# A change to a kernel

A Trainium2 kernel in Tile. Each change is traced through the code before it is run; then its result is given, and at the end why.

## The inputs

From the reference program:

~~~python
D_MODEL = 2048
BATCH = 1
SEQ = 512
DEPTH = 1
CHUNK = 64
Q_BLOCK = 128
SB_HEAD_DIM = 64
SB_WIDTH = D_MODEL // 2
SB_HEADS = SB_WIDTH // SB_HEAD_DIM
CONV_GROUP_DIM = 64
CONV_WIDTH = D_MODEL // 4
CONV_GROUPS = CONV_WIDTH // CONV_GROUP_DIM
CONV_KERNEL = 31
SG_HEAD_DIM = 128
SG_WIDTH = D_MODEL // 4
SG_HEADS = SG_WIDTH // SG_HEAD_DIM
SG_CHUNK = 128
D_MIX = SB_WIDTH + CONV_WIDTH + SG_WIDTH
D_IN_PROJ = 3 * SB_WIDTH + 2 * CONV_WIDTH + 2 * SG_WIDTH
D_FF = ((8 * D_MODEL // 3 + 255) // 256) * 256
FFN_CONV_KERNEL = 3
EPS = 1e-6
kernel_name = 'hybrid_sb_conformer_sgmlp_block'
_first_inputs = setup_inputs
_narrow_inputs = setup_inputs
~~~

The reference program's inputs, by name, type and shape:

~~~text
x: float32 [1, 512, 2048]
mix_norm: float32 [1, 2048]
w_in: float32 [1, 2048, 5120]
conv_w: float32 [1, 31, 512]
conv_b: float32 [1, 512]
conv_ln_g: float32 [1, 512]
conv_ln_b: float32 [1, 512]
sg_v_norm: float32 [1, 512]
sg_w: float32 [1, 4, 128, 128]
sg_b: float32 [1, 4, 128]
merge_norm: float32 [1, 2048]
w_out: float32 [1, 2048, 2048]
ffn_norm: float32 [1, 2048]
w_gate: float32 [1, 2048, 5632]
w_up: float32 [1, 2048, 5632]
ffn_conv_w: float32 [1, 3, 5632]
ffn_conv_b: float32 [1, 5632]
w_down: float32 [1, 5632, 2048]
final_norm: float32 [2048]
~~~

## The kernel

This version passes the check below.

~~~python
import math
from contextlib import ExitStack
import concourse.bass as bass
import concourse.tile as tile
from concourse import mybir
from concourse.masks import make_identity
from concourse._compat import with_exitstack
F32 = mybir.dt.float32
F32R = mybir.dt.float32r
AF = mybir.ActivationFunctionType
ALU = mybir.AluOpType
P = 128
S = 512
D = 2048
KT = D // P
NT = S // P
DFF = 5632
NF = DFF // P
SBW = 1024
O_K, O_V, O_CV, O_SG = 1024, 2048, 3072, 4096
CVW = 512
SGW = 512
TAPS = 31
EPS = 1e-6
SLACK = 1.0
GELU_C = math.sqrt(2.0 / math.pi)
class Issue:
    RATE = {"scalar": (0.2, 0.00083), "vector": (0.12, 0.00104), "gpsimd": (0.15, 0.0012)}
    OPS = {
        ("vector", "tensor_copy"): 0.00052, ("vector", "reciprocal"): 0.0064,
        ("gpsimd", "tensor_tensor"): 0.0024, ("scalar", "copy"): 0.00083,
    }
    def __init__(self, tc):
        nc = tc.nc
        self.tc = tc
        self.now = self.clock = 0.0
        self.free = {"scalar": 0.0, "vector": 0.0, "gpsimd": 0.0}
        self.tasks = []
        self.seq = 0
        self.scalar = _Engine(self, nc.scalar, "scalar")
        self.vector = _Engine(self, nc.vector, "vector")
        self.gpsimd = _Engine(self, nc.gpsimd, "gpsimd")
    def spawn(self, gen, delay=0.0):
        self.seq += 1
        self.tasks.append([self.now + delay, self.seq, gen])
    def _step(self, t):
        self.now = t[0]
        try:
            d = next(t[2])
            t[0] = self.now + max(d, 0.05)
        except StopIteration:
            self.tasks.remove(t)
        self.now = self.clock
    def pe(self, us):
        self.clock += us
        self.now = self.now + us
    def tick(self):
        self.now = self.clock
        while self.tasks:
            t = min(self.tasks, key=lambda t: (t[0], t[1]))
            if t[0] > self.clock:
                return
            self._step(t)
    def need(self, cond):
        while not cond():
            t = min(self.tasks, key=lambda t: (t[0], t[1]))
            self.clock = max(self.clock, t[0])
            self._step(t)
class _Engine:
    def __init__(self, issue, eng, name):
        self.issue, self.eng, self.name = issue, eng, name
    def __getattr__(self, op):
        f = getattr(self.eng, op)
        def call(*a, **k):
            out = k["out"] if "out" in k else a[0]
            n = 1
            for d in out.shape[1:]:
                n *= d
            fix, per = Issue.RATE[self.name]
            per = Issue.OPS.get((self.name, op), per)
            i = self.issue
            i.free[self.name] = max(i.free[self.name], i.now) + fix + per * n
            ins = f(*a, **k)
            if self.name == "scalar":
                i.tc.keep_in_program_order(ins)
            return i.free[self.name] - i.now + 0.1
        return call
@with_exitstack
def trunk_kernel(
    ctx: ExitStack,
    tc: tile.TileContext,
    x, mix_norm, w_in, conv_w, conv_b, conv_ln_g, conv_ln_b, sg_v_norm, sg_w, sg_b,
    merge_norm, w_out, ffn_norm, w_gate, w_up, ffn_conv_w, ffn_conv_b, w_down, final_norm,
    out,
):
    nc = tc.nc
    x, out = x[0], out[0]
    w_in, w_out, w_gate, w_up, w_down = w_in[0], w_out[0], w_gate[0], w_up[0], w_down[0]
    iss = Issue(tc)
    act_, vec, pool = iss.scalar, iss.vector, iss.gpsimd
    const = ctx.enter_context(tc.tile_pool(name="const", bufs=1))
    up_stage, mix_stage, gating_stage = ExitStack(), ExitStack(), ExitStack()
    act = up_stage.enter_context(tc.tile_pool(name="act", bufs=32))
    wp = mix_stage.enter_context(tc.tile_pool(name="wp", bufs=3))
    sb = gating_stage.enter_context(tc.tile_pool(name="sb", bufs=1))
    dram = ctx.enter_context(tc.tile_pool(name="dram", bufs=1, space=bass.MemoryType.DRAM))
    psum = ctx.enter_context(tc.tile_pool(name="psum", bufs=1, space=bass.MemoryType.PSUM))
    NS2K = 39
    def s2k(name, dt=F32):
        return sb.tile([P, S], dt, tag="s2k", bufs=NS2K, name=name)
    def mm(name):
        return psum.tile([P, S], F32, tag="mm", bufs=4, name=name)
    def zz(name):
        return psum.tile([P, S], F32, tag="zz", bufs=4, name=name)
    zfree = [4]
    def zget(name):
        while zfree[0] == 0:
            yield 0.3
        zfree[0] -= 1
        return zz(name)
    def zput():
        zfree[0] += 1
    def act_tile(name):
        return act.tile([P, S], F32R, tag="act", name=name)
    def matmul(o, lhsT, rhs, start, stop, f32=False):
        n = 1
        for d in rhs.shape[1:]:
            n *= d
        iss.pe(max(0.00042 * n * (4 if f32 else 1), 0.43 if f32 else 0.109))
        return nc.tensor.matmul(o, lhsT=lhsT, rhs=rhs, start=start, stop=stop, skip_group_check=True)
    def transpose(o, in_, identity):
        iss.pe(0.107)
        nc.tensor.transpose(out=o, in_=in_, identity=identity)
    def exp_ln_table():
        iss.free["scalar"] = max(iss.free["scalar"], iss.now) + 2.6
        tc.keep_in_program_order(nc.scalar.preload_act_table_set("natural_log_exp_and_others"))
    exp_ln_table()
    ident = const.tile([P, P], F32, name="ident")
    make_identity(nc, ident)
    rows_m = const.tile([16, P], F32, name="rows_m")
    nc.scalar.dma_start(out=rows_m, in_=mix_norm[0].rearrange("(k p) -> k p", p=P))
    def columns(rows, n, name):
        ps = zz(f"ps_{name}")
        transpose(ps[:, 0:n], rows, ident[0:n, 0:n])
        t = const.tile([P, n], F32, name=name)
        vec.tensor_copy(t, ps[:, 0:n])
        return t
    cols_m = columns(rows_m, 16, "cols_m")
    def gcol(i):
        return cols_m[:, i : i + 1] if i < 16 else cols_a[:, i - 16 : i - 15]
    ones_f = const.tile([P, P], F32, name="ones_f")
    pool.memset(ones_f, 1.0)
    neghalf = const.tile([P, 1], F32, name="neghalf")
    pool.memset(neghalf, -0.5)
    eps_t = const.tile([P, 1], F32, name="eps_t")
    pool.memset(eps_t, EPS)
    def wcols(src, c0, n=KT):
        return [(src, 4 * q, 4, c0, 256) for q in range(n // 4)]
    SB_KT = list(range(8))
    OUT_ORDER = list(range(8, 12)) + SB_KT + list(range(12, 16))
    plan = []
    for half in range(2):
        plan += wcols(w_in, O_CV + 256 * half) + wcols(w_in, O_CV + CVW + 256 * half)
    for g in range(4):
        for o in (O_V, 0, O_K):
            plan += wcols(w_in, o + 256 * g)
    for i in (2, 3, 0, 1):
        plan += wcols(w_in, O_SG + 256 * i)
    for nb in range(4):
        plan += [(w_out, OUT_ORDER[2 * i], 2, nb * S, S) for i in range(KT // 2)]
    NG = NF // 4
    last_plan = len(plan)
    raws, halves = {}, {}
    wpos = [0]
    def w_load(i):
        if i < len(plan):
            src, k0, nk, c0, ncol = plan[i]
            raws[i] = wp.tile([P, nk, ncol], F32, tag="raw", bufs=3, name="w_raw")
            nc.sync.dma_start(
                out=raws[i],
                in_=src[k0 * P : (k0 + nk) * P, c0 : c0 + ncol].rearrange("(k p) c -> p k c", p=P),
            )
    def split(hi, lo, src, hi_eng=None, lo_eng=None):
        if hi_eng is None:
            act_.copy(hi, src)
        else:
            hi_eng.tensor_copy(hi, src)
        return (lo_eng or vec).tensor_tensor(out=lo, in0=src, in1=hi.bitcast(F32), op=ALU.subtract)
    def w_split(j):
        i, s = divmod(j, 2)
        if i >= len(plan):
            return
        nk, ncol = plan[i][2] // 2, plan[i][4]
        hi = wp.tile([P, nk, ncol], F32R, tag="whi", bufs=4, name="w_hi")
        lo = wp.tile([P, nk, ncol], F32R, tag="wlo", bufs=4, name="w_lo")
        iss.now -= 1.5
        split(hi, lo, raws[i][:, s * nk : (s + 1) * nk, :])
        iss.now += 1.5
        halves[j] = (hi, lo)
        if s == 1:
            del raws[i]
            w_load(i + 3)
    def w_next():
        j = wpos[0]
        wpos[0] += 1
        return halves.pop(j)
    def w_ahead():
        if wpos[0] + 2 < 2 * last_plan:
            w_split(wpos[0] + 2)
    def mm3(o, lh, ll, rh, rl, first, last):
        matmul(o, lh, rh, first, False)
        matmul(o, lh, rl, False, False)
        return matmul(o, ll, rh, False, last)
    def proj_t(h, hook=None):
        banks = [mm("pt") for _ in range(2)]
        for kt in range(KT):
            kk = kt % 2
            if kk == 0:
                hi, lo = w_next()
            for m in range(2):
                cs = slice(m * P, (m + 1) * P)
                mm3(banks[m], hi[:, kk, cs], lo[:, kk, cs], h[kt][0], h[kt][1], kt == 0, kt == KT - 1)
                if m == 0:
                    iss.tick()
            if kk == 0:
                w_ahead()
            if hook:
                hook(kt)
            iss.tick()
        return banks
    def proj_n(h):
        banks = [mm("pn") for _ in range(2)]
        for kt in range(KT):
            kk = kt % 2
            if kk == 0:
                hi, lo = w_next()
            for tt in range(NT):
                ts_ = slice(tt * P, (tt + 1) * P)
                half = (tt % 2) * 256
                mm3(
                    banks[tt // 2][:, half : half + 256],
                    h[kt][0][:, ts_], h[kt][1][:, ts_], hi[:, kk, :], lo[:, kk, :],
                    kt == 0 and tt % 2 == 0, kt == KT - 1,
                )
                if tt == 1:
                    iss.tick()
            if kk == 0:
                w_ahead()
            iss.tick()
        return banks
    def rows_by_weight(banks, lhs, first, last, tick=True):
        hi, lo = w_next()
        for tt in range(NT):
            ts_ = slice(tt * P, (tt + 1) * P)
            end = mm3(banks[tt], lhs[0][:, ts_], lhs[1][:, ts_], hi[:, 0, :], lo[:, 0, :], first, last)
            if tt == 1:
                w_ahead()
                iss.tick()
        iss.tick()
        return end
    def rstd_cols(out_, in_, n):
        pool.tensor_scalar(out=out_, in0=in_, scalar1=1.0 / n, scalar2=EPS, op0=ALU.mult, op1=ALU.add)
        return pool.tensor_tensor(out=out_, in0=out_, in1=neghalf.to_broadcast(list(out_.shape)), op=ALU.pow)
    def rstd_wide(out_, ms):
        act_.activation(out_, ms, AF.Ln, bias=eps_t)
        yield act_.activation(out_, out_, AF.Exp, scale=-0.5)
        t = s2k("newton")
        yield pool.tensor_tensor(out=t, in0=out_, in1=out_, op=ALU.mult)
        w = vec.scalar_tensor_tensor(out=t, in0=ms, scalar=EPS, in1=t, op0=ALU.add, op1=ALU.mult)
        yield w
        zput()
        pool.tensor_scalar(out=t, in0=t, scalar1=-0.5, scalar2=1.5, op0=ALU.mult, op1=ALU.add)
        yield pool.tensor_tensor(out=out_, in0=out_, in1=t, op=ALU.mult)
    def pool_copy(out_, in_):
        return pool.tensor_scalar(out=out_, in0=in_, scalar1=1.0, scalar2=0.0, op0=ALU.mult, op1=ALU.add)
    def token_stats(name, junk_tile):
        ssq = const.tile([P, NT, 4], F32, name=f"ssq_{name}")
        rs = const.tile([P, NT], F32, name=f"rstd_{name}")
        def add(tt, b, src):
            act_.activation(junk_tile(), src, AF.Square, accum_out=ssq[:, tt, b : b + 1])
            return ssq[:, tt, b : b + 1]
        def finish_(tt):
            acc = ssq[:, tt, :]
            pool.tensor_tensor(out=acc[:, 0:2], in0=acc[:, 0:2], in1=acc[:, 2:4], op=ALU.add)
            pool.tensor_tensor(out=acc[:, 0:1], in0=acc[:, 0:1], in1=acc[:, 1:2], op=ALU.add)
            rstd_cols(rs[:, tt : tt + 1], acc[:, 0:1], D)
        return rs, add, finish_
    def token_row(rs, name):
        ps = zz("ps_row")
        for tt in range(NT):
            dg = const.tile([P, P], F32, tag="diag", bufs=2, name="diag")
            pool.tensor_scalar(
                out=dg, in0=ident, scalar1=rs[:, tt : tt + 1], scalar2=0.0, op0=ALU.mult, op1=ALU.add
            )
            matmul(ps[:, tt * P : (tt + 1) * P], ones_f, dg, True, True, f32=True)
        r = const.tile([P, S], F32, name=f"row_{name}")
        vec.tensor_copy(r, ps)
        return r
    def load_transposed(parts_, b, tag_fn, g0):
        res = []
        for c in range(4):
            ps = tag_fn("ps_tr")
            for tt in range(NT):
                transpose(ps[:, tt * P : (tt + 1) * P], parts_[tt][:, c * P : (c + 1) * P], ident)
            hi, lo = act_tile("hT_hi"), act_tile("hT_lo")
            g = gcol(g0 + 4 * b + c)
            act_.activation(hi, ps, AF.Copy, scale=g)
            vec.scalar_tensor_tensor(
                out=lo, in0=ps, scalar=g, in1=hi.bitcast(F32), op0=ALU.mult, op1=ALU.subtract
            )
            res.append((hi, lo))
        return res
    xblk = []
    for b in range(4):
        xblk.append([s2k(f"x_{b}_{tt}") for tt in range(NT)])
        for tt in range(NT):
            nc.sync.dma_start(out=xblk[b][tt], in_=x[tt * P : (tt + 1) * P, b * S : (b + 1) * S])
        if b < 3:
            w_load(b)
    rows_a = const.tile([48, P], F32, name="rows_a")
    for i, v in enumerate((merge_norm, ffn_norm)):
        nc.sync.dma_start(out=rows_a[16 * i : 16 * i + 16, :], in_=v[0].rearrange("(k p) -> k p", p=P))
    for i, v in enumerate((conv_b, conv_ln_g, conv_ln_b, sg_v_norm)):
        nc.sync.dma_start(out=rows_a[32 + 4 * i : 36 + 4 * i, :], in_=v[0].rearrange("(k p) -> k p", p=P))
    rows_c = const.tile([TAPS * 4, P], F32, name="rows_c")
    nc.sync.dma_start(out=rows_c, in_=conv_w[0].rearrange("k (c p) -> (k c) p", p=P))
    rows_f = [const.tile([2 * NF, P], F32, name=f"rows_f{i}") for i in range(2)]
    nc.sync.dma_start(out=rows_f[0], in_=ffn_conv_w[0, 0:2].rearrange("k (c p) -> (k c) p", p=P))
    nc.sync.dma_start(out=rows_f[1][0:NF, :], in_=ffn_conv_w[0, 2].rearrange("(c p) -> c p", p=P))
    nc.sync.dma_start(out=rows_f[1][NF : 2 * NF, :], in_=ffn_conv_b[0].rearrange("(c p) -> c p", p=P))
    sgb = const.tile([P, SGW], F32, name="sgb")
    nc.sync.dma_start(out=sgb, in_=sg_b[0].rearrange("h i -> (h i)").partition_broadcast(P))
    hT = load_transposed(xblk[0], 0, zz, 0)
    for j in range(3):
        w_split(j)
    def next_x(kt):
        if kt % 4 == 1 and kt < 12:
            hT.extend(load_transposed(xblk[kt // 4 + 1], kt // 4 + 1, zz, 0))
    cols_a, cols_c, cols_f = None, None, None
    def gains(kt):
        nonlocal cols_a, cols_c, cols_f
        if kt == 0:
            cols_a = columns(rows_a, 48, "cols_a")
            cols_c = columns(rows_c, TAPS * 4, "cols_c")
            cols_f = [columns(rows_f[i], 2 * NF, f"cols_f{i}") for i in range(2)]
    ones128 = const.tile([P, P], F32R, name="ones128")
    pool.tensor_scalar(out=ones128, in0=ones_f, scalar1=1.0 / 128, scalar2=0.0, op0=ALU.mult, op1=ALU.add)
    o64 = s2k("o64")[:, 0:P]
    pool.memset(o64, 0.0)
    pool.memset(o64[0:64, 0:64], 1.0 / 64)
    pool.memset(o64[64:128, 64:128], 1.0 / 64)
    ones64 = const.tile([P, P], F32R, name="ones64")
    pool_copy(ones64, o64)
    tri_f = s2k("tri_f")[:, 0:P]
    pool.memset(tri_f, -1.0)
    nc.gpsimd.affine_select(
        out=tri_f, in_=tri_f, pattern=[[-1, P]], base=0, channel_multiplier=1,
        compare_op=ALU.is_ge, fill=0.0,
    )
    tri = const.tile([P, P], F32R, name="tri")
    pool_copy(tri, tri_f)
    mask_f = s2k("mask_f")[:, 0 : 3 * P]
    pool.memset(mask_f, 0.0)
    nc.gpsimd.affine_select(
        out=mask_f[:, 0 : 2 * P].rearrange("p (n c) -> p n c", n=2),
        in_=mask_f[:, 0 : 2 * P].rearrange("p (n c) -> p n c", n=2),
        pattern=[[0, 2], [1, P]], base=0, channel_multiplier=-1, compare_op=ALU.is_gt, fill=-1e30,
    )
    mask = const.tile([P, 3 * P], F32R, name="mask")
    pool_copy(mask, mask_f)
    ident_r = const.tile([P, P], F32R, name="ident_r")
    pool_copy(ident_r, ident)
    negones = const.tile([P, P], F32R, name="negones")
    pool.tensor_scalar(out=negones, in0=ones_f, scalar1=-1.0, scalar2=0.0, op0=ALU.mult, op1=ALU.add)
    rstd1, add1, fin1 = token_stats("x", lambda: s2k("junk"))
    row1 = [None]
    def stats_x():
        for tt in range(NT):
            for b in range(4):
                add1(tt, b, xblk[b][tt])
                yield 0.7
            fin1(tt)
        yield 2.0
        row1[0] = token_row(rstd1, "x")
    iss.spawn(stats_x())
    Yn = [None] * KT
    def col_sum(o, ones, t):
        hi, lo = s2k("cs_hi", F32R), s2k("cs_lo", F32R)
        yield split(hi, lo, t, hi_eng=vec) + SLACK
        matmul(o, ones, hi, True, False)
        matmul(o, ones, lo, False, True)
        yield 0.2
    def finish(kt, Y, ones):
        sq = s2k("sq")
        yield act_.activation(sq, Y, AF.Square)
        ss = yield from zget("ss")
        yield from col_sum(ss, ones, sq)
        yield from rstd_wide(sq, ss)
        yn = s2k("Yn")
        yield vec.scalar_tensor_tensor(
            out=yn, in0=Y, scalar=gcol(16 + kt), in1=sq, op0=ALU.mult, op1=ALU.mult
        )
        Yn[kt] = yn
    def conv_tile(ct, h):
        acc = s2k("cv_acc")
        def tap(k):
            return cols_c[:, 4 * k + ct : 4 * k + ct + 1]
        yield vec.tensor_scalar(
            out=acc, in0=h, scalar1=tap(TAPS - 1), scalar2=gcol(48 + ct), op0=ALU.mult, op1=ALU.add
        )
        for k in range(TAPS - 2, -1, -1):
            sh = TAPS - 1 - k
            yield vec.scalar_tensor_tensor(
                out=acc[:, sh:S], in0=h[:, 0 : S - sh], scalar=tap(k), in1=acc[:, sh:S], op0=ALU.mult, op1=ALU.add
            )
        return acc
    def conv_norm(acc):
        mu = yield from zget("mu")
        yield from col_sum(mu, ones64, acc)
        w = vec.tensor_tensor(out=acc, in0=acc, in1=mu, op=ALU.subtract)
        yield w
        zput()
        sq = s2k("cv_sq")
        yield act_.activation(sq, acc, AF.Square)
        var = yield from zget("var")
        yield from col_sum(var, ones64, sq)
        yield from rstd_wide(sq, var)
        yield pool.tensor_tensor(out=acc, in0=acc, in1=sq, op=ALU.mult)
    conv_in, conv_out = [], []
    def conv_worker():
        for ct in range(4):
            while len(conv_in) <= ct:
                yield 1.0
            acc = yield from conv_tile(ct, conv_in[ct])
            yield from conv_norm(acc)
            conv_out.append(acc)
        for ct in range(4):
            w = act_.activation(
                conv_out[ct], conv_out[ct], AF.Silu, bias=gcol(56 + ct), scale=gcol(52 + ct)
            )
        exp_ln_table()
        yield w
        for ct in range(4):
            yield from finish(8 + ct, conv_out[ct], ones64)
    def glu(a, s):
        for m in range(2):
            w = act_.activation(s[m], s[m], AF.Sigmoid)
        exp_ln_table()
        yield w
        for m in range(2):
            yield pool.tensor_tensor(out=a[m], in0=a[m], in1=s[m], op=ALU.mult)
            conv_in.append(a[m])
    iss.spawn(conv_worker())
    def by_row(banks, name):
        res = [s2k(name) for _ in banks]
        for m, t in enumerate(res):
            w = vec.tensor_tensor(out=t, in0=banks[m], in1=row1[0], op=ALU.mult)
        return res, w
    for half in range(2):
        banks = proj_t(hT, next_x if half == 0 else None)
        if half == 0:
            gains(0)
            iss.need(lambda: row1[0] is not None)
        a_sb, _ = by_row(banks, "cv_a")
        g_sb, w = by_row(proj_t(hT), "cv_g")
        iss.spawn(glu(a_sb, g_sb), w)
    def evac_v(banks):
        tiles = []
        for tt in range(NT):
            vf = sb.tile([P, 256], F32, tag="vf", bufs=2, name="vf")
            src = banks[tt // 2][:, (tt % 2) * 256 : (tt % 2) * 256 + 256]
            act_.activation(vf, src, AF.Copy, scale=rstd1[:, tt : tt + 1])
            v = sb.tile([P, 4, 2, 64], F32R, tag="v", bufs=8, name="v")
            vfr = vf.rearrange("p (h d) -> p h d", h=4)
            act_.copy(v[:, :, 0, :], vfr)
            vec.tensor_tensor(out=v[:, :, 1, :], in0=vfr, in1=v[:, :, 0, :].bitcast(F32), op=ALU.subtract)
            tiles.append(v)
        return tiles
    HALF = [(slice(0, 64), slice(64, 128)), (slice(64, 128), slice(0, 64))]
    heads_in = []
    def stack_q(f, i):
        a, b = HALF[i]
        qt = s2k("qt", F32R)
        yield act_.copy(qt[a, :], f[a, :])
        yield vec.tensor_tensor(out=qt[b, :], in0=f[a, :], in1=qt[a, :].bitcast(F32), op=ALU.subtract)
        return qt
    def stack_k(f, i):
        a, b = HALF[i]
        k1, k2 = s2k("k1", F32R), s2k("k2", F32R)
        yield act_.copy(k1[a, :], f[a, :])
        pool_copy(k1[b, :], k1[a, :].bitcast(F32))
        yield vec.tensor_tensor(out=k2[a, :], in0=f[a, :], in1=k1[a, :].bitcast(F32), op=ALU.subtract)
        yield pool_copy(k2[b, :], k2[a, :].bitcast(F32)) + SLACK
        return k1, k2
    def stack_group(qf, kf, v):
        for hl in range(4):
            q = yield from stack_q(qf[hl // 2], hl % 2)
            k = yield from stack_k(kf[hl // 2], hl % 2)
            heads_in.append((q, k, v))
            while len(heads_in) > started[0] + 1:
                yield 1.0
    started, merged = [0], [0]
    SEGS = {"C": ((3, 0, 256), (2, 256, 256)), "B": ((1, 0, 128),), "A": ((0, 0, 0),)}
    REAL = {"C": slice(128, 512), "B": slice(0, 384), "A": slice(0, 512)}
    class Head:
        pass
    def scores(hd, bank):
        z = hd.z[bank] = yield from zget("z_" + bank)
        for n, (j, c, t0) in enumerate(SEGS[bank]):
            ks = slice(j * P, (j + 1) * P)
            o = z[:, c : c + S - t0]
            matmul(o, hd.k[0][:, ks], hd.q[:, t0:S], n == 0, False)
            matmul(o, hd.k[1][:, ks], hd.q[:, t0:S], False, False)
        c = REAL[bank].start
        matmul(z[:, c : c + 256], ident_r, mask[:, 0:256] if bank == "C" else mask[:, 128:384], False, False)
    def add_later(hd, bank, e):
        if bank == "C":
            o, prev, real = e[:, 384:512], e[:, 128:256], slice(256, 512)
        else:
            o, prev, real = e[:, 128:384], hd.sp["C"][:, 256:512], slice(0, 384)
        yield vec.tensor_tensor(out=o, in0=o, in1=prev, op=ALU.add)
        sh, sl = s2k("lt_hi", F32R), s2k("lt_lo", F32R)
        yield split(sh[:, real], sl[:, real], e[:, real]) + SLACK
        hd.later = (sh, sl)
        hd.summed.append(bank)
    def bank_chain(hd, bank):
        yield from scores(hd, bank)
        z, segs, real = hd.z[bank], SEGS[bank], REAL[bank]
        yield 0.2
        e = s2k("e")
        act_.activation(e[:, real], z[:, real], AF.Abs)
        act_.activation(e[:, real], e[:, real], AF.Exp, scale=-1.0)
        yield act_.activation(e[:, real], e[:, real], AF.Ln, bias=1.0)
        yield vec.scalar_tensor_tensor(
            out=e[:, real], in0=z[:, real], scalar=0.0, in1=e[:, real], op0=ALU.max, op1=ALU.add
        )
        sh, sl = s2k("sp_hi", F32R), s2k("sp_lo", F32R)
        if bank == "C":
            pool.memset(sh[:, 0:P].bitcast(F32), 0.0)
            pool.memset(sl[:, 0:P].bitcast(F32), 0.0)
        yield act_.copy(sh[:, real], e[:, real])
        w = vec.tensor_tensor(out=sl[:, real], in0=e[:, real], in1=sh[:, real].bitcast(F32), op=ALU.subtract)
        yield w + SLACK
        while len(hd.summed) < "CBA".index(bank):
            yield 0.3
        for part in (sh, sl):
            for j, c, t0 in segs:
                w = S - t0
                matmul(z[:, c : c + w], tri, part[:, c : c + w], False, False)
        c, w, c0 = {"C": (256, 256, 0), "B": (128, 256, 256), "A": (128, 384, 0)}[bank]
        for part in (sh, sl) if bank == "C" else hd.later:
            matmul(z[:, c : c + w], negones, part[:, c0 : c0 + w], False, False)
        hd.sp[bank] = e
        if bank != "A":
            iss.spawn(add_later(hd, bank, e))
        yield 0.2
        wt = s2k("w")
        hd.exps += 1
        w = act_.activation(wt[:, real], z[:, real], AF.Exp)
        yield w
        zput()
        wh, wl = s2k("wt_hi", F32R), s2k("wt_lo", F32R)
        if bank == "C":
            pool.memset(wh[:, 0:P].bitcast(F32), 0.0)
            pool.memset(wl[:, 0:P].bitcast(F32), 0.0)
        yield split(wh[:, real], wl[:, real], wt[:, real], hi_eng=vec) + SLACK
        if bank == "C":
            hd.av = yield from zget("av")
        while hd.av is None:
            yield 0.3
        for pi, part in enumerate((wh, wl)):
            for n, (j, c, t0) in enumerate(segs):
                matmul(
                    hd.av[:, t0:S], hd.v[j][:, hd.h % 4].rearrange("p a d -> p (a d)"), part[:, c : c + S - t0],
                    bank == "C" and n == 0 and pi == 0, False,
                )
        hd.done += 1
    ypairs = {}
    def merge_av(hd):
        while hd.done < 3:
            yield 0.3
        if hd.h % 2 == 0:
            ypairs[hd.h // 2] = s2k("ypair")
        y = ypairs[hd.h // 2]
        a, b = HALF[hd.h % 2]
        yield 0.2
        yield act_.copy(y[a, :], hd.av[b, :])
        w = vec.tensor_tensor(out=y[a, :], in0=y[a, :], in1=hd.av[a, :], op=ALU.add)
        merged[0] += 1
        yield w
        zput()
        if hd.h % 2 == 1:
            yield from finish(hd.h // 2, y, ones64)
    def attention_worker():
        for h in range(16):
            while len(heads_in) <= h:
                yield 1.0
            started[0] += 1
            hd = Head()
            hd.h, (hd.q, hd.k, hd.v) = h, heads_in[h]
            hd.z, hd.sp, hd.exps, hd.done, hd.av, hd.summed = {}, {}, 0, 0, None, []
            for i, bank in enumerate("CBA"):
                iss.spawn(bank_chain(hd, bank), 1.4 * i)
            iss.spawn(merge_av(hd), 1.0)
            while hd.av is None:
                yield 0.3
    iss.spawn(attention_worker())
    for g in range(4):
        banks = proj_n(hT)
        iss.need(lambda: merged[0] >= 4 * (g - 1))
        v = evac_v(banks)
        banks = proj_t(hT)
        qf = [s2k("q_f") for _ in range(2)]
        for m in range(2):
            vec.scalar_tensor_tensor(
                out=qf[m], in0=banks[m], scalar=0.125, in1=row1[0], op0=ALU.mult, op1=ALU.mult
            )
        kf, w = by_row(proj_t(hT), "k_f")
        iss.spawn(stack_group(qf, kf, v), w)
    wst = const.tile([P, 4, P], F32, name="wst")
    wraw = s2k("wraw")
    nc.scalar.dma_start(out=wraw.rearrange("p (h j) -> p h j", h=4), in_=sg_w[0].rearrange("h i j -> i h j"))
    def gate_weights():
        yield 6.0
        ps = yield from zget("ps_ws")
        for h in range(4):
            transpose(ps[:, h * P : (h + 1) * P], wraw[:, h * P : (h + 1) * P], ident)
        yield 0.2
        w = vec.tensor_copy(wst, ps.rearrange("p (h i) -> p h i", h=4))
        yield w
        zput()
        pool.memset(wst[64:128, :, 0:64], 0.0)
    iss.spawn(gate_weights())
    mixed = [None] * 4
    def gate_v(half):
        st = sb.tile([P, NT, 2], F32, tag="sgst", bufs=2, name="sgst")
        for tt in range(NT):
            dst = vn[tt][:, 256 * half : 256 * half + 256]
            for i in range(2):
                junk = sb.tile([P, P], F32, tag="sgj", bufs=2, name="sgj")
                w = act_.activation(junk, dst[:, i * P : (i + 1) * P], AF.Square, accum_out=st[:, tt, i : i + 1])
        yield w
        yield rstd_cols(st, st, P)
        for tt in range(NT):
            for i in range(2):
                sl = vn[tt][:, (2 * half + i) * P : (2 * half + i + 1) * P]
                w = vec.tensor_scalar(out=sl, in0=sl, scalar1=st[:, tt, i : i + 1], scalar2=None, op0=ALU.mult)
            yield w
        for h in (2 * half, 2 * half + 1):
            mx = yield from zget("mixed")
            for n in range(NT):
                matmul(
                    mx[:, n * P : (n + 1) * P], vn[n][:, h * P : (h + 1) * P], wst[:, h, :], True, True, f32=True
                )
            yield 0.2
            Y = s2k("sg_y")
            w = vec.scalar_tensor_tensor(
                out=Y.rearrange("p (n i) -> p n i", n=NT), in0=mx.rearrange("p (n i) -> p n i", n=NT),
                scalar=gcol(60 + h), in1=sgb[:, None, h * P : (h + 1) * P].to_broadcast([P, NT, P]),
                op0=ALU.mult, op1=ALU.add,
            )
            yield w
            zput()
            mixed[h] = Y
    def gate_u(half, u):
        for i in range(2):
            h = 2 * half + i
            while mixed[h] is None:
                yield 0.3
            yield vec.tensor_tensor(out=mixed[h], in0=mixed[h], in1=u[i], op=ALU.mult)
            iss.spawn(finish(12 + h, mixed[h], ones128))
    vn = [s2k("sg_v") for _ in range(NT)]
    for half in range(2):
        banks = proj_n(hT)
        for tt in range(NT):
            dst = vn[tt][:, 256 * half : 256 * half + 256]
            src = banks[tt // 2][:, (tt % 2) * 256 : (tt % 2) * 256 + 256]
            w = act_.activation(dst, src, AF.Gelu_apprx_tanh, scale=rstd1[:, tt : tt + 1])
        exp_ln_table()
        iss.spawn(gate_v(half), w)
    yT = {}
    def out_operand(kt):
        iss.need(lambda: Yn[kt] is not None)
        hi, lo = act_tile("yT_hi"), act_tile("yT_lo")
        split(hi, lo, Yn[kt])
        yT[kt] = (hi, lo)
    def first_operands(kt):
        if kt in (4, 7, 10, 13):
            out_operand(OUT_ORDER[len(yT)])
    for half in range(2):
        u, _ = by_row(proj_t(hT, first_operands if half else None), "sg_u")
        for t in u:
            w = act_.activation(t, t, AF.Gelu_apprx_tanh)
        exp_ln_table()
        iss.spawn(gate_u(half, u), w)
    rstd2, add2, fin2 = token_stats("x1", lambda: tmp("junk"))
    x1 = [[None] * NT for _ in range(4)]
    x1_dram = [[dram.tile([P, S], F32, name=f"x1_{nb}_{tt}") for tt in range(NT)] for nb in range(4)]
    def right_pool(stage, name, **k):
        return stage.enter_context(tc.tile_pool(name=name, bufs=1, side="right", reuse_waits="tile", **k))
    x1_stage = ExitStack()
    def open_up_stage():
        nonlocal tmp_pool, raw_pool, x1_pool, act2
        gating_stage.close()
        tmp_pool = right_pool(up_stage, "tmp")
        raw_pool = right_pool(up_stage, "raw")
        act2 = right_pool(up_stage, "act2")
        x1_pool = right_pool(x1_stage, "x1")
    tmp_pool = raw_pool = x1_pool = act2 = None
    def tmp(name):
        return tmp_pool.tile([P, S], F32, tag="tmp", bufs=12, name=name)
    groups = [(w, 256 * fp) for fp in range(NF // 2) for w in (w_gate, w_up)]
    blk = {}
    def blk_load(g):
        if g < len(groups):
            src, c0 = groups[g]
            for h in range(2):
                for q in range(2):
                    t = raw_pool.tile([P, 4, 256], F32, tag="raw", bufs=6, name="b_raw")
                    k0 = (8 * h + 4 * q) * P
                    nc.sync.dma_start(
                        out=t, in_=src[k0 : k0 + 4 * P, c0 : c0 + 256].rearrange("(k p) c -> p k c", p=P)
                    )
                    blk[g, h, q] = t
    HT = S // 2
    R, fa, late = {}, {}, [0]
    def r_tile(name, first=False):
        if first:
            return act2.tile([P, S], F32R, tag="ra", bufs=16, name=name)
        late[0] += 1
        if late[0] <= 32:
            return act_tile(name)
        return act2b.tile([P, S], F32R, tag="rb", bufs=8, name=name)
    def turned(kt, tag_fn, name):
        ps = tag_fn("ps_tr")
        for tt in range(NT):
            transpose(ps[:, tt * P : (tt + 1) * P], x1[kt // 4][tt][:, (kt % 4) * P : (kt % 4 + 1) * P], ident)
        f = tmp(name)
        act_.activation(f, ps, AF.Copy, scale=gcol(32 + kt))
        return f
    def halves_of(t):
        return t[:, 0:HT], t[:, HT:S]
    def build_a(j, tag_fn):
        fa[j] = f = turned(j, tag_fn, "f_a")
        hi, lo = r_tile("ra_hi", True), r_tile("ra_lo", True)
        f0, f1 = halves_of(f)
        for at, name in enumerate(("R11", "T1")):
            if at:
                vec.tensor_tensor(out=f0, in0=f1, in1=f0, op=ALU.subtract)
            h, l = halves_of(hi)[at], halves_of(lo)[at]
            split(h, l, f0)
            R[name, j] = (h, l)
    def build_b(j, tag_fn):
        f, t = turned(j + 8, tag_fn, "f_b"), tmp("t_b")
        t1, r12 = halves_of(fa.pop(j))
        r21, r22 = halves_of(f)
        t2, t3 = halves_of(t)
        hi, lo = r_tile("rb_hi"), r_tile("rb_lo")
        split(hi, lo, f)
        R["R21", j], R["R22", j] = zip(halves_of(hi), halves_of(lo))
        pool.tensor_tensor(out=t3, in0=r22, in1=r12, op=ALU.subtract)
        vec.tensor_tensor(out=t2, in0=r22, in1=t1, op=ALU.subtract)
        hi, lo = r_tile("rc_hi"), r_tile("rc_lo")
        split(hi, lo, t)
        R["T2", j], R["T3", j] = zip(halves_of(hi), halves_of(lo))
        vec.tensor_tensor(out=r21, in0=r21, in1=t2, op=ALU.subtract)
        h, l = halves_of(r_tile("rd"))
        split(h, l, r21)
        R["T4", j] = (h, l)
    WHEN = {1: {3: 0, 6: 1, 9: 2, 12: 3}, 2: {3: 4, 6: 5, 9: 6, 12: 7}, 3: {6: 0, 9: 1, 12: 2, 14: 3}}
    for nb in range(4):
        tag_fn, other = (mm, zz) if nb % 2 == 0 else (zz, mm)
        banks = [tag_fn("po") for _ in range(NT)]
        for n, kt in enumerate(OUT_ORDER):
            if nb == 0 and n + 4 < KT:
                out_operand(OUT_ORDER[n + 4])
            rows_by_weight(banks, yT[kt], n == 0, n == KT - 1)
            if nb == 0 and n == KT - 5:
                open_up_stage()
            if n in WHEN.get(nb, ()):
                (build_b if nb == 3 else build_a)(WHEN[nb][n], other)
            if n == KT - 5:
                for tt in range(NT):
                    x1[nb][tt] = x1_pool.tile([P, S], F32, tag="x1", bufs=8, name="x1")
                    nc.sync.dma_start(out=x1[nb][tt], in_=x[tt * P : (tt + 1) * P, nb * S : (nb + 1) * S])
        for tt in range(NT):
            vec.tensor_tensor(out=x1[nb][tt], in0=x1[nb][tt], in1=banks[tt], op=ALU.add)
            add2(tt, nb, x1[nb][tt])
            nc.sync.dma_start(out=x1_dram[nb][tt], in_=x1[nb][tt])
        if nb == 2:
            blk_load(0)
    mix_stage.close()
    sp = up_stage.enter_context(tc.tile_pool(name="split", bufs=1, reuse_waits="tile"))
    SEQ = (
        ("L11", "R11"), ("S1", "T1"), ("L12", "R21"), ("S3", "T3"), ("S2", "T2"), ("S4", "R22"), ("L22", "T4"),
    )
    UNITS = [(g, i, q) for g in range(len(groups)) for i in range(7) for q in range(2)]
    sums, parts = {}, {}
    def raw_block(g, name, q):
        return blk[g, int(name[2]) - 1, q][:, :, (int(name[1]) - 1) * P : int(name[1]) * P]
    def operand(g, name, q):
        return raw_block(g, name, q) if name[0] == "L" else sums[g, name, q]
    SUMS = {
        "S1": ("L21", "L22", ALU.add), "S3": ("L11", "L21", ALU.subtract),
        "S2": ("S1", "L11", ALU.subtract), "S4": ("L12", "S2", ALU.subtract),
    }
    def make_sum(n):
        g, i, q = UNITS[n]
        name = SEQ[i][0]
        if name in SUMS:
            a, b, op = SUMS[name]
            if g == 1 and name == "S1":
                t = tmp("b_sum").rearrange("p (k c) -> p k c", k=4)
            else:
                t = sp.tile([P, 4, P], F32, tag="sum", bufs=5, name="b_sum")
            pool.tensor_tensor(out=t, in0=operand(g, a, q), in1=operand(g, b, q), op=op)
            sums[g, name, q] = t
    def make_split(n):
        g, i, q = UNITS[n]
        if i == 0 and q == 0 and g > 0:
            blk_load(g + 1)
        hi = sp.tile([P, 4, P], F32R, tag="bhi", bufs=5, name="b_hi")
        lo = sp.tile([P, 4, P], F32R, tag="blo", bufs=4, name="b_lo")
        src = operand(g, SEQ[i][0], q)
        if SEQ[i][0] in SUMS:
            hp = zz("b_hp").rearrange("p (k c) -> p k c", k=4)
            act_.copy(hi, src)
            act_.copy(hp.bitcast(F32R), src)
            vec.tensor_tensor(out=lo, in0=src, in1=hp, op=ALU.subtract)
        else:
            split(hi, lo, src)
        parts[n] = (hi, lo)
    def fcol(k, f):
        return cols_f[k // 2][:, (k % 2) * NF + f : (k % 2) * NF + f + 1]
    t_dram = [dram.tile([P, S], F32, name=f"t_{f}") for f in range(NF)]
    sil = {}
    def gate_out(f, c):
        vec.tensor_tensor(out=c, in0=c, in1=row2, op=ALU.mult)
        s = tmp("ff_c")
        yield
        act_.activation(s, c, AF.Identity, bias=fcol(3, f), scale=fcol(2, f))
        yield
        for k in (1, 0):
            sh = 2 - k
            vec.scalar_tensor_tensor(
                out=s[:, sh:S], in0=c[:, 0 : S - sh], scalar=fcol(k, f), in1=s[:, sh:S],
                op0=ALU.mult, op1=ALU.add,
            )
            yield
        yield
        act_.activation(s, s, AF.Silu)
        yield
        pool.tensor_tensor(out=s, in0=s, in1=row2, op=ALU.mult)
        sil[f] = s
    def up_out(f, c):
        yield
        pool.tensor_tensor(out=c, in0=c, in1=sil.pop(f), op=ALU.mult)
        nc.sync.dma_start(out=t_dram[f], in_=c)
    AHEAD, SUM_AHEAD = 4, 6
    banks_of, outs_of = {}, {}
    def product(n):
        g, i, q = UNITS[n]
        if g not in banks_of:
            b1, b2 = mm("pt"), mm("pt")
            banks_of[g] = (*halves_of(b1), *halves_of(b2))
            outs_of[g] = (tmp("ff_g0"), tmp("ff_g1"))
        X, Y, Z1, Z2 = banks_of[g]
        acc = (X, Z1, Y, Z2, X, Z1, Z2)[i]
        hi, lo = parts.pop(n)
        for kk in range(4):
            rh, rl = R[SEQ[i][1], 4 * q + kk]
            mm3(acc, hi[:, kk, :], lo[:, kk, :], rh, rl, i < 2 and q == 0 and kk == 0, q == 1 and kk == 3)
        if q == 0:
            return
        (c11, c12), (c21, c22) = (halves_of(c) for c in outs_of[g])
        f0 = 2 * (g // 2)
        out_fn = gate_out if g % 2 == 0 else up_out
        if i == 2:
            act_.copy(c11, X)
            vec.tensor_tensor(out=c11, in0=c11, in1=Y, op=ALU.add)
        elif i == 3:
            vec.tensor_copy(c22, Z1)
            vec.tensor_tensor(out=c22, in0=c22, in1=Z2, op=ALU.add)
        elif i == 4:
            u_of[g] = tmp("ff_u")[:, 0:HT]
            act_.copy(u_of[g], X)
            vec.tensor_tensor(out=c22, in0=c22, in1=u_of[g], op=ALU.add)
        elif i == 5:
            vec.tensor_tensor(out=c12, in0=u_of[g], in1=Z1, op=ALU.add)
            out_steps.append(out_fn(f0, outs_of[g][0]))
        elif i == 6:
            vec.tensor_tensor(out=c21, in0=u_of[g], in1=Z2, op=ALU.add)
            out_steps.append(out_fn(f0 + 1, outs_of[g][1]))
    u_of = {}
    out_steps = []
    def run_steps():
        for st in list(out_steps):
            if next(st, st) is st:
                out_steps.remove(st)
    order = list(range(len(UNITS)))
    order[:28] = [*range(0, 4), *range(14, 18), *range(4, 14), *range(18, 28)]
    for n in range(SUM_AHEAD):
        make_sum(order[n])
    blk_load(1)
    for n in range(AHEAD):
        make_split(order[n])
    for j in range(4, 8):
        build_b(j, zz)
        if j == 5:
            x1_stage.close()
            act2b = right_pool(up_stage, "act2b")
    for tt in range(NT):
        fin2(tt)
    row2 = token_row(rstd2, "x1")
    for n, u in enumerate(order):
        if n + SUM_AHEAD < len(order):
            make_sum(order[n + SUM_AHEAD])
        if n + AHEAD < len(order):
            make_split(order[n + AHEAD])
        product(u)
        run_steps()
    while out_steps:
        run_steps()
    up_stage.close()
    d_stage = ctx.enter_context(ExitStack())
    dp = d_stage.enter_context(tc.tile_pool(name="down", bufs=1, reuse_waits="tile"))
    dplan = [(f, nb) for kg in range(4) for nb in range(4) for f in range(10 * kg, 10 * kg + 10, 2)]
    dplan += [(f, nb) for nb in range(4) for f in (40, 42)]
    n_steps = 2 * 16 * 5
    raw_d, halves_d, t_parts = {}, {}, {}
    def dn_load(i):
        if i < len(dplan):
            f, nb = dplan[i]
            raw_d[i] = dp.tile([P, 2, S], F32, tag="raw", bufs=4, name="w_raw")
            nc.sync.dma_start(
                out=raw_d[i],
                in_=w_down[f * P : (f + 2) * P, nb * S : (nb + 1) * S].rearrange("(k p) c -> p k c", p=P),
            )
    def big(name):
        return dp.tile([P, S], F32R, tag="big", bufs=52, name=name)
    def dn_split(j):
        i, s = divmod(j, 2)
        if i >= len(dplan):
            return
        if j < n_steps:
            hi = dp.tile([P, S], F32R, tag="whi", bufs=4, name="w_hi")
            lo = dp.tile([P, S], F32R, tag="wlo", bufs=4, name="w_lo")
        else:
            hi, lo = big("w_hi"), big("w_lo")
        split(hi, lo, raw_d[i][:, s, :])
        halves_d[j] = (hi, lo)
        if s == 1:
            del raw_d[i]
            dn_load(i + 4)
    t_raw = {}
    def t_load(f):
        if f < NF:
            t_raw[f] = dp.tile([P, S], F32, tag="t_raw", bufs=4, name="t_raw")
            nc.sync.dma_start(out=t_raw[f], in_=t_dram[f])
    def t_split(f):
        if f < NF:
            hi, lo = big("t_hi"), big("t_lo")
            split(hi, lo, t_raw.pop(f))
            t_parts[f] = (hi, lo)
            t_load(f + 4)
    for f in range(4):
        t_load(f)
        dn_load(f)
    t_next = 0
    for _ in range(4):
        t_split(t_next)
        t_next += 1
    for j in range(3):
        dn_split(j)
    x1 = [[dp.tile([P, S], F32, name=f"x2_{nb}_{tt}") for tt in range(NT)] for nb in range(4)]
    j = 0
    n_last = n_steps
    for kg in range(4):
        for nb in range(4):
            banks = [(mm if nb % 2 else zz)("pd") for _ in range(NT)]
            if kg == 0:
                for tt in range(NT):
                    nc.sync.dma_start(out=x1[nb][tt], in_=x1_dram[nb][tt])
            for f in range(10 * kg, 10 * kg + 10):
                if t_next < min(NF, 10 * kg + 24) and (t_next < 10 * kg + 10 or j % 2 == 0):
                    t_split(t_next)
                    t_next += 1
                if j + 3 < n_steps:
                    dn_split(j + 3)
                elif n_last < 2 * len(dplan):
                    dn_split(n_last)
                    n_last += 1
                hi, lo = halves_d.pop(j)
                j += 1
                for tt in range(NT):
                    ts_ = slice(tt * P, (tt + 1) * P)
                    th, tl = t_parts[f]
                    mm3(banks[tt], th[:, ts_], tl[:, ts_], hi, lo, f == 10 * kg, f == 10 * kg + 9)
            for tt in range(NT):
                vec.tensor_tensor(out=x1[nb][tt], in0=x1[nb][tt], in1=banks[tt], op=ALU.add)
    gain = [dp.tile([P, S], F32, name=f"gain{nb}") for nb in range(4)]
    for nb in range(4):
        nc.sync.dma_start(out=gain[nb], in_=final_norm[nb * S : (nb + 1) * S].partition_broadcast(P))
    rstd3, add3, _ = token_stats("o", lambda: dp.tile([P, S], F32, tag="junk", bufs=2, name="junk"))
    ms3 = const.tile([P, NT, 4], F32, name="ms3")
    for tt in range(NT):
        ts_ = slice(tt * P, (tt + 1) * P)
        for nb in range(4):
            bank = mm("pl") if tt % 2 == 0 else zz("pl")
            for f in range(4):
                while n_last <= min(n_steps + 4 * nb + f + 3, n_steps + 15):
                    dn_split(n_last)
                    n_last += 1
                hi, lo = halves_d[n_steps + 4 * nb + f]
                th, tl = t_parts[NF - 4 + f]
                mm3(bank, th[:, ts_], tl[:, ts_], hi, lo, f == 0, f == 3)
            o = x1[nb][tt]
            vec.tensor_tensor(out=o, in0=o, in1=bank, op=ALU.add)
            ss = add3(tt, nb, o)
            pool.tensor_scalar(
                out=ms3[:, tt, nb : nb + 1], in0=ss, scalar1=1.0 / D,
                scalar2=ms3[:, tt, nb - 1 : nb] if nb else EPS, op0=ALU.mult, op1=ALU.add,
            )
            vec.tensor_tensor(out=o, in0=o, in1=gain[nb], op=ALU.mult)
        r = rstd3[:, tt : tt + 1]
        pool.tensor_tensor(out=r, in0=ms3[:, tt, 3:4], in1=neghalf, op=ALU.pow)
        for nb in range(4):
            o = x1[nb][tt]
            if nb % 2 == 0:
                vec.tensor_scalar(out=o, in0=o, scalar1=r, scalar2=None, op0=ALU.mult)
            else:
                act_.activation(o, o, AF.Copy, scale=r)
            nc.sync.dma_start(out=out[ts_, nb * S : (nb + 1) * S], in_=o)
_INS = ['x', 'mix_norm', 'w_in', 'conv_w', 'conv_b', 'conv_ln_g', 'conv_ln_b', 'sg_v_norm', 'sg_w', 'sg_b',
        'merge_norm', 'w_out', 'ffn_norm', 'w_gate', 'w_up', 'ffn_conv_w', 'ffn_conv_b', 'w_down', 'final_norm']
_OUTS = [((1, 512, 2048), 'float32')]
def kernel(**inputs):
    import numpy as _np
    import concourse.bacc as _bacc
    import concourse.tile as _tile
    from concourse import mybir as _mybir
    from concourse.bass_utils import run_bass_kernel_spmd as _run
    nc = _bacc.Bacc("TRN2", target_bir_lowering=False, num_devices=1)
    arrays, args = {}, []
    for name in _INS:
        a = _np.ascontiguousarray(inputs[name])
        arrays[f"in_{name}_dram"] = a
        args.append(nc.dram_tensor(f"in_{name}_dram", a.shape, _mybir.dt.from_np(a.dtype), kind="ExternalInput").ap())
    for i, (shape, dtype) in enumerate(_OUTS):
        dt = _mybir.dt.from_np(_np.dtype(dtype))
        args.append(nc.dram_tensor(f"out_{i}_dram", shape, dt, kind="ExternalOutput").ap())
    with _tile.TileContext(nc) as tc:
        trunk_kernel(tc, *args)
    r = _run(nc, [arrays], core_ids=[0])
    got = tuple(r.results[0][f"out_{i}_dram"] for i in range(len(_OUTS)))
    return got[0]
~~~

## The check

Each version is built for the chip and then run in the instruction-level simulator with its race detector on. The run must end, and the outputs must be finite and agree with the reference within bounds. A version can fail by a data race, a semaphore race, a deadlock, NaN or inf, wrong values, a read of memory that it has not written, or a refusal by the build. The simulator fills memory that was never written with NaN and refuses most reads of bytes that still belong to an earlier tile. Tile gives a tile its slot at its first write; tiles of one tag take their slots in the order in which the code first writes them, while other ready work may be reordered; a deadlock over slots is found when the kernel is built. The race detector takes semaphore waits and drains, with what follows from them, as order. Queue order serves between TensorE's matmuls and transposes, except in the row-tile case below; on another engine it does not order a compute instruction's write after an earlier compute instruction's read, whatever the distance. It also counts as data races, when nothing orders them, two engines on one PSUM bank and 32-partition quadrant, reads included; two matmuls from different row tiles of one tiling mode into one bank and quadrant; and two Pool instructions in which different Q7 cores both read or both write the same 16 partitions, the cores being counted from each operand's start partition. A wait on an engine's compute instruction covers its earlier compute instructions. Most reads of SBUF or PSUM bytes last written under another tensor's name are refused, padding included.

## Change 1, to the kernel above

~~~diff
--- before.py
+++ after.py
@@ -698,14 +698,13 @@
     x1_dram = [[dram.tile([P, S], F32, name=f"x1_{nb}_{tt}") for tt in range(NT)] for nb in range(4)]
     def right_pool(stage, name, **k):
         return stage.enter_context(tc.tile_pool(name=name, bufs=1, side="right", reuse_waits="tile", **k))
-    x1_stage = ExitStack()
     def open_up_stage():
         nonlocal tmp_pool, raw_pool, x1_pool, act2
         gating_stage.close()
         tmp_pool = right_pool(up_stage, "tmp")
         raw_pool = right_pool(up_stage, "raw")
         act2 = right_pool(up_stage, "act2")
-        x1_pool = right_pool(x1_stage, "x1")
+        x1_pool = right_pool(up_stage, "x1")
     tmp_pool = raw_pool = x1_pool = act2 = None
     def tmp(name):
         return tmp_pool.tile([P, S], F32, tag="tmp", bufs=12, name=name)
@@ -730,7 +729,7 @@
         late[0] += 1
         if late[0] <= 32:
             return act_tile(name)
-        return act2b.tile([P, S], F32R, tag="rb", bufs=8, name=name)
+        return x1_pool.tile([P, S], F32R, tag="x1", bufs=8, name=name)
     def turned(kt, tag_fn, name):
         ps = tag_fn("ps_tr")
         for tt in range(NT):
@@ -767,7 +766,7 @@
         h, l = halves_of(r_tile("rd"))
         split(h, l, r21)
         R["T4", j] = (h, l)
-    WHEN = {1: {3: 0, 6: 1, 9: 2, 12: 3}, 2: {3: 4, 6: 5, 9: 6, 12: 7}, 3: {6: 0, 9: 1, 12: 2, 14: 3}}
+    WHEN = {1: {3: 0, 6: 1, 9: 2, 12: 3}, 2: {3: 4, 6: 5, 9: 6, 12: 7}, 3: {2: 0, 5: 1, 8: 2, 11: 3}}
     for nb in range(4):
         tag_fn, other = (mm, zz) if nb % 2 == 0 else (zz, mm)
         banks = [tag_fn("po") for _ in range(NT)]
@@ -785,7 +784,8 @@
                     nc.sync.dma_start(out=x1[nb][tt], in_=x[tt * P : (tt + 1) * P, nb * S : (nb + 1) * S])
         for tt in range(NT):
             vec.tensor_tensor(out=x1[nb][tt], in0=x1[nb][tt], in1=banks[tt], op=ALU.add)
-            add2(tt, nb, x1[nb][tt])
+            if nb < 3:
+                add2(tt, nb, x1[nb][tt])
             nc.sync.dma_start(out=x1_dram[nb][tt], in_=x1[nb][tt])
         if nb == 2:
             blk_load(0)
@@ -863,7 +863,6 @@
         if g not in banks_of:
             b1, b2 = mm("pt"), mm("pt")
             banks_of[g] = (*halves_of(b1), *halves_of(b2))
-            outs_of[g] = (tmp("ff_g0"), tmp("ff_g1"))
         X, Y, Z1, Z2 = banks_of[g]
         acc = (X, Z1, Y, Z2, X, Z1, Z2)[i]
         hi, lo = parts.pop(n)
@@ -872,6 +871,10 @@
             mm3(acc, hi[:, kk, :], lo[:, kk, :], rh, rl, i < 2 and q == 0 and kk == 0, q == 1 and kk == 3)
         if q == 0:
             return
+        if i < 2:
+            return
+        if g not in outs_of:
+            outs_of[g] = (tmp("ff_g0"), tmp("ff_g1"))
         (c11, c12), (c21, c22) = (halves_of(c) for c in outs_of[g])
         f0 = 2 * (g // 2)
         out_fn = gate_out if g % 2 == 0 else up_out
@@ -898,26 +901,37 @@
             if next(st, st) is st:
                 out_steps.remove(st)
     order = list(range(len(UNITS)))
-    order[:28] = [*range(0, 4), *range(14, 18), *range(4, 14), *range(18, 28)]
+    order[:28] = [
+        *range(0, 4), *range(14, 18), 4, 6, 18, 20, 5, *range(7, 14), 19, *range(21, 28),
+    ]
+    assert sorted(order[:28]) == list(range(28))
     for n in range(SUM_AHEAD):
         make_sum(order[n])
     blk_load(1)
     for n in range(AHEAD):
         make_split(order[n])
-    for j in range(4, 8):
-        build_b(j, zz)
-        if j == 5:
-            x1_stage.close()
-            act2b = right_pool(up_stage, "act2b")
-    for tt in range(NT):
-        fin2(tt)
-    row2 = token_row(rstd2, "x1")
+    build_b(4, zz)
+    build_b(5, zz)
+    row2 = None
+    def more_rows(n):
+        nonlocal row2
+        if n == 0:
+            build_b(6, zz)
+        elif n == 1:
+            for tt in range(NT):
+                add2(tt, 3, x1[3][tt])
+            build_b(7, zz)
+        elif n == 6:
+            for tt in range(NT):
+                fin2(tt)
+            row2 = token_row(rstd2, "x1")
     for n, u in enumerate(order):
         if n + SUM_AHEAD < len(order):
             make_sum(order[n + SUM_AHEAD])
         if n + AHEAD < len(order):
             make_split(order[n + AHEAD])
         product(u)
+        more_rows(n)
         run_steps()
     while out_steps:
         run_steps()
~~~

### Trace

1. The diff, hunk by hunk.
- `x1_stage` goes; `x1_pool` (right side, tag "x1", 8 slots of 2 KiB) is held by `up_stage`.
- `r_tile`: the tiles after the 32nd come from `x1_pool`, tag "x1", in place of `act2b`.
- `WHEN[3]`: `build_b` 0..3 at n = 2, 5, 8, 11.
- `add2` for nb = 3 leaves the output projection.
- `outs_of[g]` (two "tmp" tiles) is made at the first q = 1, i >= 2 product.
- `order[:28]` is permuted anew; this alters the code order of `make_sum`, `make_split` and `product`, so of tags "sum" (5), "bhi" (5) and "blo" (4).
- `build_b` 6 and 7, `add2(tt, 3)`, `fin2` and `row2` move into `more_rows`.

2. The pool move. `x1_stage.close()` and `act2b` are both gone, and no printed line still names either. The footprint is 8 x 2 KiB at the same place, so space does not grow. The F32R tiles in tag "x1" have the same byte size as the F32 ones.

3. Slots of tag "x1". Each `build_b` takes five `r_tile`s. Builds 0..5 take 30, build 6 takes two more "act" tiles and three "x1", build 7 takes five "x1". The first four can use slots of `x1[2]`, whose readers (kt 8..11, `add2`, the DMA) are all earlier. The last four need `x1[3]` released. Its readers are `turned(12..15)`, the moved `add2` and the DMA to `x1_dram`. Question: can build 7 wait on itself? `turned(15, ...)` comes first in `build_b`, and `add2(tt, 3, ...)` stands before `build_b(7, zz)`, so no.

4. `WHEN[3]`. `build_b(0)` at n = 2 reads `x1[2]`, added at the end of nb = 2, before nb = 3 begins. Its PSUM tag `mm` is freed by those same adds. `build_b(3)` at n = 11 stands before the `x1[3]` allocation at `KT - 5`. Closed.

5. The new order is 0,1,2,3,14,15,16,17,4,6,18,20,5,7..13,19,21..27: 28 units, each once. With n = 14g + 2i + q, the q = 1 units that need `build_b` 4..7 begin with unit 5 at position 12. Build 7 is issued after position 1. Every R entry exists.

6. PSUM accumulation. `start` is set only for i = 0 and i = 1 at q = 0, kk = 0, and each clears a whole bank by the Trainium skill's PSUM page. Units 0 and 2 open b1 and b2 before Y and Z2 are touched; units 14 and 16 do so for g = 1. `c11` reads X at position 12, before unit 8 adds to X at position 14. Z1 is copied at position 13, before unit 10 at 16. Closed.

7. `row2` is set after n = 6; the first `gate_out` step runs after unit 11 at position 17. The moved `outs_of` line changes nothing for i < 2, since no branch used those tiles there. Closed.

8. Raw slots. `raw` has `bufs=6`. `blk_load(0)` fills four; `blk_load(1)` loads (1,0,0), (1,0,1), (1,1,0), (1,1,1). The first two fit in the free slots; (1,1,0), the seventh tile, must wait for one raw tile of g = 0 to be released. Unit 16 is S1 of g = 1, `"S1": ("L21", "L22", ALU.add)`, and L22 is `blk[1, 1, 0]`. So `make_sum(16)` waits on that release.

9. What releases a g = 0 raw tile?
- (0,0,0) holds L11 and L21 for q = 0. It is read by split 0, sum 2, sum 6 and sum 8 (`"S2": ("S1", "L11", ...)`).
- (0,0,1) likewise needs sum 9.
- (0,1,q) holds L12 and L22, read last by the S4 sum (unit 10 or 11) and the L22 split (12 or 13).

Sum 8 is the gate for the first, and S4 in turn needs S2.

10. Does sum 8 get a "sum" slot in time? Units 16 and 17 go to `tmp("b_sum")`, so tag "sum" is first written in the order 2, 3, 6, 20, 7, 8, 9. With `bufs=5` the tiles of 2, 3, 6, 20 and 7 fill it, and 8 is the sixth. In the old order the sequence was 2, 3, 6, 7, 8: sum 8 held the fifth slot and could run while 16 was blocked.

11. Which of the five can be released before sum 8?
- Sum 2 is read by sum 8 itself, so a slot of it cannot be free at sum 8's first write.
- Sum 3 is read by sum 9, later in the same tag.
- Sum 6 is released after `make_split(6)`, position 9.
- Sum 20 is released after `make_split(20)`, position 11.
- Sum 7 is released after `make_split(7)`, position 13; its later readers are none.

The splits at positions 9, 11 and 13 follow `make_split(16)` at position 6.

12. Can split 6 pass split 16? `split` sources from `SUMS` run `act_.copy(hi, src)`, and the `_Engine` wrapper calls `i.tc.keep_in_program_order(ins)` for the scalar engine. The copy for 16 must precede the copy for 6. Tag "bhi" orders their first writes the same way. So split 6 waits on split 16.

13. The cycle: split 16 needs sum 16; sum 16 needs the DMA into `blk[1, 1, 0]`; that needs a raw slot; a raw slot needs sum 8 (or 9, or an S4 that follows them); sum 8 needs a "sum" slot; that slot needs split 6, 20 or 7; each of these stands behind split 16 on the scalar engine. Question: can Pool reordering break it? Sums 6, 20 and 7 may pass 16, since they read tiles already loaded, but that only fills the five slots. Free choice of slot does not help, as none of the five is releasable.

14. Check against the passing order: sums 2, 3, 6, 7, 8 use five slots, sum 8 releases (0,0,0) and lets (1,1,0) load. Split 2 and sum 8 release sum 2's slot, which goes to sum 9. Sum 9 releases (0,0,1) and lets (1,1,1) load for unit 17. The old order has no cycle; inserting unit 20 ahead of unit 7 and 8 took the one slot it lived on.

15. Weighing: the "x1" reuse, the late `add2` and PSUM accumulation close. The slot cycle over "sum", "raw" and the ordered scalar copies holds on every schedule and is found when the kernel is built, before any value is computed. The forecast is a deadlock over slots.

Verdict before the run: it deadlocks (chance of passing: 6 in 100).

### Result

The version deadlocked.

~~~text
DeadlockException: Deadlock detected!
Tile b_raw_7777 (needed by I-7778, InstDMACopy from kernel.py::720) is waiting for a slot of tag 'raw' of pool 'raw' (bufs=6); all of that tag's slots are held by b_raw_7353, b_raw_7355, b_raw_7357, b_raw_7359, b_raw_7773, b_raw_7775.
Tile b_sum_8086 (needed by I-8087, InstTensorTensor from kernel.py::83) is waiting for a slot of tag 'sum' of pool 'split' (bufs=5); all of that tag's slots are held by b_sum_7769, b_sum_7771, b_sum_7961, b_sum_7999, b_sum_8066.
If the tiles on a line above must be live at the same time, raise bufs= for their tag or give some of them another tag.
  line 1066, in kernel: with _tile.TileContext(nc) as tc:
~~~

## Trying a fix

Steps 10 to 13 found it: `b_raw_7777` is the (1,1,0) tile, `b_sum_8086` is sum 8, and its five holders are sums 2, 3, 6, 20 and 7. Sum 20 needs a slot outside tag "sum"; `tmp`, already used for 16 and 17, keeps the new order.

~~~diff
--- before.py
+++ after.py
@@ -810,5 +810,5 @@
         if name in SUMS:
             a, b, op = SUMS[name]
-            if g == 1 and name == "S1":
+            if n in (16, 17, 20):
                 t = tmp("b_sum").rearrange("p (k c) -> p k c", k=4)
             else:
~~~

Tag "sum" is again written 2, 3, 6, 7, 8, so sum 8 runs without split 16 and frees (0,0,0); sum 9 takes sum 2's slot and frees (0,0,1). New risk: `tmp` is written in code order, so build 6 follows sum 16 and the last `add2` follows sum 17; neither sum needs them. About eleven of twelve `tmp` slots are live with both groups open, sum 20 included. A hidden second fault remains possible. Chance of passing: 82 in 100.

The patched version passed the check.

The run confirms that with unit 20 out of tag "sum" the slot cycle is gone and the rest of the change passes; the patched version was not run on a chip. It is a cure: `order` is kept, and it gives up one `tmp` slot while sum 20 lives. "sum 20 included" is wrong: its sole reader, `make_split(20)`, precedes group 1's `outs_of`. The count of about eleven is too high as well: in code order six `tmp` tiles are live when group 1's `outs_of` is made, namely the two outputs of each group and two `ff_c` tiles. A sixth "sum" buffer is another place, untested and its room unshown.

## Why change 1 failed

The rule is the check's: tiles of one tag are first written in code order, and a slot comes free only after the last use of its tile. A tile whose use must free another full tag therefore needs a slot that is unused, or that comes free without any work that waits on that other tag. Nothing in the kernel states this. Before the change it held because unit 8 came fifth in a tag of five.

On a chip. The build stops while the instructions are being ordered, so no program exists and nothing reaches a chip.

The trace in hindsight. The forecast was right, and steps 8 to 13 decided it. Step 12 rests on `keep_in_program_order`, whose body is not printed, and on the order of first writes in tag "bhi", which the check states; the message agrees but does not name that edge. Step 4 closes without counting tag "act"; the code gives at least one spare, as six, 12, 18 and 24 yT tiles are past their last read when builds 0 to 3 have asked for five, 10, 15 and 20. The trace named no second fault, and the other edits also stand in the patched version, which passed.

To carry over. When a change permutes the order in which tiles of one tag are first written, list that tag's allocations in the new order with the last use that frees each slot, and check that the tile whose use must free another full tag still gets a slot without any use that waits on that other tag.
